# A change to a kernel

A Trainium2 kernel in raw Bass. Each change is traced through the code before it is run; then its result is given, and at the end why.

## The inputs

From the reference program:

~~~python
D_MODEL = 1024
BATCH = 1
SEQ = 1024
DEPTH = 1
DEC_BATCH = 8
DEC_SEQ = 1
PAST_LEN = 8192
PAGE_SIZE = 128
POOL_WIDTH = D_MODEL // 2
POOL_WINDOWS = (2, 4, 8, 16)
N_POOL_GROUPS = len(POOL_WINDOWS)
POOL_GROUP_DIM = POOL_WIDTH // N_POOL_GROUPS
POOL_STATE_LEN = max(POOL_WINDOWS) - 1
N_HEADS = 8
QK_NOPE_DIM = 64
QK_ROPE_DIM = 32
QK_HEAD_DIM = QK_NOPE_DIM + QK_ROPE_DIM
V_HEAD_DIM = 64
MLA_WIDTH = N_HEADS * V_HEAD_DIM
Q_LORA_RANK = 384
KV_LORA_RANK = 256
MIX_WIDTH = POOL_WIDTH + MLA_WIDTH
IN_WIDTH = POOL_WIDTH + Q_LORA_RANK + KV_LORA_RANK + QK_ROPE_DIM
D_FF = 2816
CONV_WIDTH = 3
CONV_STATE_LEN = CONV_WIDTH - 1
ROPE_BASE = 10000.0
RMS_EPS = 1e-6
Q_BLOCK = 128
kernel_name = "hymba_pool_mla_convffn_step"
~~~

The reference program's inputs, by name, type and shape:

~~~text
x_prompt: float32 [1, 1024, 1024]
x_sample: float32 [8, 1, 1024]
cache_ckv: float32 [1, 640, 128, 256]
cache_kpe: float32 [1, 640, 128, 32]
state_pool: float32 [1, 8, 15, 512]
state_conv: float32 [1, 8, 2, 2816]
page_table: int32 [8, 64]
g_mix: float32 [1, 1024]
w_in: float32 [1, 1024, 1184]
g_q_a: float32 [1, 384]
w_uq: float32 [1, 384, 768]
g_qn: float32 [1, 80]
g_kv_a: float32 [1, 256]
w_uk: float32 [1, 256, 8, 64]
g_kn: float32 [1, 80]
w_uv: float32 [1, 256, 8, 64]
w_pool: float32 [1, 4, 128, 128]
s_pool: float32 [1, 512]
g_out: float32 [1, 1024]
w_o: float32 [1, 1024, 1024]
g_ffn: float32 [1, 1024]
w_gate: float32 [1, 1024, 2816]
w_up: float32 [1, 1024, 2816]
conv_w: float32 [1, 3, 2816]
conv_b: float32 [1, 2816]
w_down: float32 [1, 2816, 1024]
~~~

## The kernel

This version passes the check below. Parts that the changes do not touch are left out, as marked.

~~~python
from contextlib import ExitStack
import math
import numpy as np
import concourse.bass as bass
from concourse import mybir
F32 = mybir.dt.float32
F32R = mybir.dt.float32r
I32 = mybir.dt.int32
ALU = mybir.AluOpType
ACT = mybir.ActivationFunctionType
AX = mybir.AxisListType
P = 128
D = 1024
DC = D // P
SEQ = 1024
NB = 8
PAST = 8192
PAGE = 128
TOK = SEQ + NB
NT = SEQ // P + 1
PT = NT - 1
# ... lines 22 to 24 left out
NH, DN, DR, DV = 8, 64, 32, 64
DH = DN + DR
HR = DR // 2
RQ = 384
# ... lines 29 to 33 left out
EPS = 1e-6
# ... lines 35 to 61 left out
    def sem(self, name):
        return SEMAPHORES.alloc(self.nc, f"{self.tag}_{name}")
POST = [(0, 1, 0) for _ in range(NT)]
class Steps:
    def __init__(self, eng, sem, base=None):
        self.eng, self.sem, self.n, self.base = eng, sem, 0, base
# ... lines 68 to 77 left out
def newton_rsqrt(dve, step, out, mean, guess, tmp):
    step(dve.tensor_tensor(tmp, guess, guess, ALU.mult))
    step(dve.tensor_tensor(tmp, tmp, mean, ALU.mult))
    step(dve.tensor_scalar(tmp, tmp, -0.5, 1.5, ALU.mult, ALU.add))
    return dve.tensor_tensor(out, tmp, guess, ALU.mult)
def inputs_and_heads(nc, io, keep):
    ORDER = [0, 1, PT, *range(2, PT)]
# ... lines 85 to 88 left out
    pos = keep.pos = {i: n for n, i in enumerate(ORDER)}
    group = lambda g: (slice(32 * g, 32 * g + NB), slice(g * GW, (g + 1) * GW))
    with ExitStack() as stack:
# ... lines 92 to 113 left out
        rot = c.sb("rot", [P, 4, HR])
# ... lines 115 to 133 left out
        keep.counts = c.at("counts", [P, 4, 16], F32, free_raw + 4480)
        averaged, counts_in = keep.averaged, keep.counts_in = c.sem("averaged"), c.sem("counts_in")
        w_in = [c.sem(f"w_in{n}") for n in range(DC)]
        s_in, s_guessed, s_normed, s_turned, s_scaled, s_projected, s_kept = (
# ... lines 138 to 150 left out
        projected = c.sem("projected")
        squared, gl_done = c.sem("squared"), c.sem("gl_done")
        u_out = c.sem("u_out")
        cq_normed, ckv_normed, kpe_out = c.sem("cq_normed"), c.sem("ckv_normed"), c.sem("kpe_out")
        roped = c.sem("roped")
        stored_kv = [c.sem(f"stored_kv{n}") for n in range(2)]
        stored_u, stored_pe, copied = c.sem("stored_u"), c.sem("stored_pe"), c.sem("copied")
        state_in, state_turned, state_kept = c.sem("state_in"), c.sem("state_turned"), c.sem("state_kept")
        keep.projected, keep.u_out, keep.kpe_out, keep.state_kept = projected, u_out, kpe_out, state_kept
        keep.u_kept, keep.q_kept, keep.kv_kept, keep.w_kv_in = u_kept, q_kept, kv_kept, w_kv_in
        keep.q_turned, keep.kv_turned, keep.stored_kv = q_turned, kv_turned, stored_kv
        keep.roped, keep.w_lo_done, keep.pages_in = roped, w_lo_done, pages_in
# ... lines 163 to 222 left out
        def _(act):
# ... lines 224 to 236 left out
            def keep_sample():
                act.wait_ge(s_projected, 1)
                for g in range(GROUPS):
                    rows, cols = group(g)
# ... lines 241 to 297 left out
            def kept_latents(n):
                i, bq, bk = ORDER[n], POST[n][1], POST[n][2]
                cols = slice(i * P, (i + 1) * P)
# ... lines 301 to 348 left out
        def _(pe):
# ... lines 350 to 372 left out
            def sample_part(k):
# ... lines 374 to 378 left out
                for g in range(GROUPS):
                    rows, cols = group(g)
# ... lines 381 to 384 left out
            def post_unit(n, which):
                bank = POST[n][which]
# ... lines 387 to 430 left out
            for i in range(2, PT):
                pe.wait_ge(kpe_out, pos[i - 2] + 1)
                pe.wait_ge(u_out, pos[i - 2] + 1)
# ... lines 434 to 454 left out
        def _(dve):
            step = Steps(dve, dve_step)
            nc.vector.memset(eps[:], EPS).then_inc(eps_set, 1)
# ... lines 458 to 465 left out
            def norm_sample():
                at = slice(PT, NT)
                dve.wait_ge(s_guessed, 1)
# ... lines 469 to 471 left out
            def scale_sample():
                dve.wait_ge(s_turned, 1)
                nc.vector.tensor_tensor(sT[:], tr[:, 0, 0:DC * NB].rearrange("p (c t) -> p c t", t=NB),
                                        g_mix[:].unsqueeze(2).to_broadcast([P, DC, NB]), ALU.mult).then_inc(s_scaled, 1)
            def lo(n):
                for half in range(2):
                    dve.wait_ge(hi_done, 2 * n + half + 1)
                    nc.vector.tensor_tensor(hT_lo[:, n % 2, 4 * half:4 * half + 4, :],
                                            tr[:, half, :].rearrange("p (c t) -> p c t", t=P),
                                            hT_hi[:, n % 2, 4 * half:4 * half + 4, :].bitcast(F32),
                                            ALU.subtract).then_inc(lo_done, 1)
            def latents(n):
# ... lines 484 to 509 left out
                if n >= 1:
                    dve.wait_ge(roped, n)
# ... lines 512 to 516 left out
            for k in range(DC):
                dve.wait_ge(w_hi_done, k + 1)
                dve.wait_ge(w_in[k], 16)
                nc.vector.scalar_tensor_tensor(out=w_lo[:, k, :], in0=w_raw[k], scalar=g_mix[:, k:k + 1],
                                               in1=w_hi[:, k, :].bitcast(F32), op0=ALU.mult,
                                               op1=ALU.subtract).then_inc(w_lo_done, 1)
# ... lines 523 to 547 left out
        def _(pool):
# ... lines 549 to 555 left out
            pool.dma_start(keep.cos[:], io["rope_cos"]).then_inc(const_in, 16)
            pool.dma_start(keep.sin[:], io["rope_sin"]).then_inc(const_in, 16)
            def rotate(n):
                pool.wait_ge(kpe_out, n + 1)
                a, b_ = kpe_raw[:, 0:HR], kpe_raw[:, HR:DR]
                i = ORDER[n]
                cos, sin = keep.cos[:, i, :], keep.sin[:, i, :]
# ... lines 563 to 567 left out
                nc.gpsimd.tensor_tensor(keep.kpe[:, i, HR:DR], rot[:, 2, :], rot[:, 3, :], ALU.add).then_inc(roped, 1)
# ... lines 569 to 580 left out
            def average(i):
                c0, add = HIST + i * P, ALU.add
                uT = keep.uT
                pool.wait_ge(u_kept, pos[i] + 1)
# ... lines 585 to 601 left out
            def subtract(i):
                tile = keep.uT[:, :, HIST + i * P:HIST + (i + 1) * P]
                nc.gpsimd.tensor_tensor(tile, mean, tile, ALU.subtract).then_inc(averaged, 1)
# ... lines 605 to 616 left out
class Heads:
    HALF = 512
    def __init__(self, nc, io, keep, c, tr, out):
        self.nc, self.io, self.keep, self.T, self.out = nc, io, keep, tr, out
        self.w_uq = c.at("w_uq", [P, RQ // P, NH * DH], F32, keep.base)
# ... lines 622 to 632 left out
        self.w_pool = place("w_pool", [P, 4, P])
        self.s_pool = place("s_pool", [P, 4])
        self.g_col = place("g_col", [DH, 2])
        self.gqk_col = place("gqk_col", [DH, 1])
        self.g_row = place("g_row", [P, 2, DH])
        self.sq_q = place("sq_q", [P, NH * DH])
        self.sq_e = place("sq_e", [P, DR])
        self.k_nat = place("k_nat", [P, 2, NH, DH])
        self.sq_k = place("sq_k", [P, NH * DN])
# ... lines 642 to 646 left out
        self.mean, self.log, self.guess, self.rs = (place(n, [P, 2 * NH]) for n in ("mean", "log", "guess", "rs"))
        self.s_sum = place("s_sum", [P, 4, NB])
        self.kpe_ss = place("kpe_ss", [P, NT])
        assert at <= keep.spare_end
        self.lat_hi = [c.at("lat_hi0", [P, 5, P], F32R, keep.mixT_at), lat_hi1]
        self.lat = keep.latT
        self.lat_lo = c.at("lat_lo", [P, 5, NT * P], F32R, keep.cqT_at)
        half = keep.mixT_at + 4 * 4 * TOK
# ... lines 655 to 660 stand in the diff
        self.consts, self.w_uq_in = c.sem("consts"), c.sem("w_uq_in")
        self.w_split = c.sem("w_split")
        self.w_halved = c.sem("w_halved")
        self.lat_hi_done, self.lat_lo_done = c.sem("lat_hi_done"), c.sem("lat_lo_done")
        self.projected, self.units, self.unit_out = c.sem("projected"), c.sem("units"), c.sem("unit_out")
        self.squared, self.summed, self.guessed = c.sem("squared"), c.sem("summed"), c.sem("guessed")
# ... lines 667 to 683 stand in the diff
    def K(self, i):
        return self.out[:, (i + 1) % 2, 0, :]
    def load_queries(self, sp):
        sp.dma_start(self.w_uq[:], self.io["w_uq"][0].rearrange("(c p) n -> p c n", p=P)).then_inc(self.w_uq_in, 16)
    def sync(self, sp):
        nc, io, keep, consts = self.nc, self.io, self.keep, self.consts
        col = lambda ap, a, n: ap[0, a:a + n].rearrange("(p o) -> p o", o=1)
        sp.wait_ge(keep.projected, PT)
        with nc.allow_non_contiguous_dma(reason="gains as columns, a few hundred values"):
            for j, name in enumerate(("g_qn", "g_kn")):
                sp.dma_start(self.g_col[0:DN + HR, j:j + 1], col(io[name], 0, DN + HR)).then_inc(consts, 16)
                sp.dma_start(self.g_col[DN + HR:DH, j:j + 1], col(io[name], DN, HR)).then_inc(consts, 16)
            sp.dma_start(self.s_pool[:], io["s_pool"][0].rearrange("(g p) -> p g", p=P)).then_inc(consts, 16)
        sp.dma_start(self.w_pool[:], io["w_pool"][0].rearrange("g c d -> c g d")).then_inc(consts, 16)
        for j, name in enumerate(("g_qn", "g_kn")):
            sp.dma_start(self.g_row[:, j, 0:DN + HR], row_broadcast(io[name], DN + HR)).then_inc(consts, 16)
        sp.dma_start(keep.causal[:], io["causal"]).then_inc(keep.mask_in, 16)
    def project_first(self, pe, between):
        nc, keep, w_uk, w_uq = self.nc, self.keep, self.keep.w_uk, self.w_uq
        cols, Q, K, G = slice(0, P), self.Q(0), self.K(0), 4 * DH
        for sem in (keep.u_out, keep.kpe_out, keep.q_kept, keep.kv_kept):
            pe.wait_ge(sem, NT - 1)
        pe.wait_ge(keep.w_kv_in, 32)
        for k in range(2):
            nc.tensor.matmul(K, keep.ckvT[:, k, cols], w_uk[:, k, :], start=(k == 0), stop=(k == 1))
        between()
        pe.wait_ge(self.w_uq_in, 16)
        for k in range(RQ // P):
# ... lines 712 to 722 stand in the diff
            pe.wait_ge(self.k_ready, i - 1)
        pe.wait_ge(self.lat_lo_done, i)
        self.latent_product(self.K(i), i, 0)
    def project_queries(self, pe, i, k):
        nc, cols, Q, G = self.nc, slice(i * P, (i + 1) * P), self.Q(i), 4 * DH
        h, l = self.lat_hi[i % 2], self.lat_lo
        if i == 1:
            pe.wait_ge(self.w_split, 2 + k)
        for n in range(3):
            for g in range(2):
                w = self.uq_lo[:, k, g * G:(g + 1) * G] if n == 1 else self.uq_hi[2 * k + g]
                last = nc.tensor.matmul(Q[:, g, 0:G], l[:, k, cols] if n == 2 else h[:, k, :], w,
                                        start=(k == 0 and n == 0), stop=(k == 2 and n == 2))
        if k == RQ // P - 1:
            last.then_inc(self.projected, 1)
    def latent_product(self, out, i, which):
        nc, cols, h, l = self.nc, slice(i * P, (i + 1) * P), self.lat_hi[i % 2], self.lat_lo
        hi, lo = self.u_hi[which], self.u_lo[which]
        for k in range(2):
            for n, (a, w) in enumerate(((h[:, 3 + k, :], hi), (h[:, 3 + k, :], lo), (l[:, 3 + k, cols], hi))):
                last = nc.tensor.matmul(out, a, w[:, k, :], start=(k == 0 and n == 0), stop=(k == 1 and n == 2))
        return last
    def tensor(self, pe):
        nc, keep, T, number, units = self.nc, self.keep, self.T, self.number, self.units
        dT, w_pool = keep.uT, self.w_pool
        def bank(n):
            if n >= 2:
                pe.wait_ge(self.unit_out, n - 1)
            else:
                for sem in (keep.u_kept, keep.q_kept, keep.kv_kept):
                    pe.wait_ge(sem, NT)
            return T[:, n % 2, :]
        def values(i):
            t = bank(number[i, 0])
            if i == 0:
                for k in range(2):
                    last = nc.tensor.matmul(t, keep.ckvT[:, k, 0:P], keep.w_uv[:, k, :], start=(k == 0), stop=(k == 1))
            else:
                if i == 1:
                    pe.wait_ge(self.w_split, 2 + RQ // P)
                last = self.latent_product(t, i, 1)
            last.then_inc(units, 1)
        def turn(i, u):
            t = bank(number[i, u])
            src = (self.k_nat if u < 3 else self.q_nat)[:, i % 2]
            if u == 1:
                pe.wait_ge(self.k_ready, i + 1)
            if u == 3:
                pe.wait_ge(self.rotated, i + 1)
            for j in range(4):
                last = nc.tensor.transpose(t[0:DH, j * P:(j + 1) * P], src[:, 4 * ((u - 1) % 2) + j, :],
                                           keep.ident[:])
            last.then_inc(units, 1)
        def pooled(g, j):
            pe.wait_ge(self.averaged, PT)
            nc.tensor.matmul(bank(number["y", g, j])[:, 0:self.HALF], w_pool[:, g, :],
                             dT[:, g, HIST + j * self.HALF:HIST + (j + 1) * self.HALF],
                             start=True, stop=True).then_inc(units, 1)
        self.project_keys(pe, 1)
# ... lines 782 to 813 stand in the diff
    def queries_hi(self, act):
        nc, G = self.nc, 4 * DH
        act.wait_ge(self.w_uq_in, 16)
        for k in range(RQ // P):
            for g in range(2):
                nc.scalar.activation(self.uq_hi[2 * k + g], self.w_uq[:, k, g * G:(g + 1) * G], ACT.Copy)\
                  .then_inc(self.w_halved, 1)
    def latents_hi(self, act, i):
        for sem in (self.keep.q_kept, self.keep.kv_kept):
            act.wait_ge(sem, self.keep.pos[i] + 1)
        if i >= 3:
            act.wait_ge(self.units, self.number[i - 2, 0] + 1)
            act.wait_ge(self.projected, i - 1)
        self.nc.scalar.activation(self.lat_hi[i % 2][:], self.lat[:, :, i * P:(i + 1) * P], ACT.Copy)\
          .then_inc(self.lat_hi_done, 1)
    def scalar(self, act, keep_last_u, keep_last_latents):
        nc, keep, T, number = self.nc, self.keep, self.T, self.number
        sq_q, sq_k, sq_e, kpe_ss, s_pool = self.sq_q, self.sq_k, self.sq_e, self.kpe_ss, self.s_pool
        step = Steps(act, self.act_step)
        def squares(i):
            act.wait_ge(self.projected, i + 1)
            if i >= 1:
                act.wait_ge(self.summed, i)
            nc.scalar.activation(sq_q[:].rearrange("p (g n) -> p g n", g=2), self.Q(i)[:, :, 0:4 * DH], ACT.Square)
            nc.scalar.activation(sq_k[:], self.K(i), ACT.Square)
            if i >= 1:
                act.wait_ge(self.squared, i)
            act.wait_ge(keep.roped, keep.pos[i] + 1)
            nc.scalar.activation(sq_e[:], keep.kpe[:, i, :], ACT.Square,
                                 accum_out=kpe_ss[:, i:i + 1]).then_inc(self.squared, 1)
        def guesses(i):
            act.wait_ge(self.summed, i + 1)
            if i >= 1:
                act.wait_ge(self.k_ready, i)
            step(nc.scalar.activation(self.log[:], self.mean[:], ACT.Ln))
            nc.scalar.activation(self.guess[:], self.log[:], ACT.Exp, scale=-0.5).then_inc(self.guessed, 1)
        def keep_units(i, us):
            for u in us:
                n = number[i, u]
                act.wait_ge(self.units, n + 1)
                t = T[:, n % 2, :]
                heads = t[0:DH, :].rearrange("p (h t) -> p h t", t=P)
                hs = slice(4 * ((u - 1) % 2), 4 * ((u - 1) % 2) + 4)
                cols = slice(i * P, (i + 1) * P)
                if u == 0:
                    nc.scalar.activation(keep.v[:, i, :], t[:, :], ACT.Copy).then_inc(self.unit_out, 1)
                elif u < 3:
                    nc.scalar.activation(keep.kT[:, hs, cols], heads, ACT.Copy).then_inc(self.unit_out, 1)
                else:
                    if i == 0 and u == 3:
                        act.wait_ge(self.gains, 1)
                    nc.scalar.activation(keep.qT[:, hs, cols], heads, ACT.Copy,
                                         scale=self.gqk_col[:]).then_inc(self.unit_out, 1)
# ... lines 867 to 872 stand in the diff
        guesses(0)
        def keep_pooled(g, j):
            n = number["y", g, j]
# ... lines 876 to 907 stand in the diff
        self.nc.vector.tensor_tensor(self.u_lo[0][:], self.u_raw[0][:], self.u_hi[0][:].bitcast(F32), ALU.subtract)\
          .then_inc(self.w_split, 1)
    def queries_lo(self, dve):
        nc = self.nc
        G = 4 * DH
        for k in range(RQ // P):
            for g in range(2):
                dve.wait_ge(self.w_halved, 2 * k + g + 2)
                last = nc.vector.tensor_tensor(self.uq_lo[:, k, g * G:(g + 1) * G], self.w_uq[:, k, g * G:(g + 1) * G],
                                               self.uq_hi[2 * k + g].bitcast(F32), ALU.subtract)
            last.then_inc(self.w_split, 1)
    def latents_lo(self, dve, i):
        dve.wait_ge(self.lat_hi_done, i)
        cols = slice(i * P, (i + 1) * P)
        self.nc.vector.tensor_tensor(self.lat_lo[:, :, cols], self.lat[:, :, cols], self.lat_hi[i % 2][:].bitcast(F32),
                                     ALU.subtract).then_inc(self.lat_lo_done, 1)
    def vector(self, dve):
        nc, keep = self.nc, self.keep
        sq_q, sq_k, kpe_ss, ss, mean, log, guess, rs = (self.sq_q, self.sq_k, self.kpe_ss, self.ss, self.mean, self.log,
                                                        self.guess, self.rs)
        g_row, q_nat, k_nat, s_sum = self.g_row, self.q_nat, self.k_nat, self.s_sum
        step = Steps(dve, self.dve_step)
# ... lines 930 to 935 left out
        def columns():
            dve.wait_ge(self.consts, 16 * self.NCONST)
            nc.vector.scalar_tensor_tensor(out=self.gqk_col[:], in0=self.g_col[:, 0:1], scalar=SCALE,
                                           in1=self.g_col[:, 1:2], op0=ALU.mult, op1=ALU.mult).then_inc(self.gains, 1)
        def values_lo():
            dve.wait_ge(self.w_halved, 2 + RQ // P * 2)
            nc.vector.tensor_tensor(self.u_lo[1][:], self.u_raw[1][:], self.u_hi[1][:].bitcast(F32), ALU.subtract)\
              .then_inc(self.w_split, 1)
        def sums(i):
            dve.wait_ge(self.squared, i + 1)
# ... lines 946 to 948 left out
            nc.vector.tensor_scalar(mean[:], ss[:].rearrange("p a h -> p (a h)"), 1.0 / DH, EPS,
                                    ALU.mult, ALU.add).then_inc(self.summed, 1)
        def scale_heads(i):
            b = i % 2
            dve.wait_ge(self.guessed, i + 1)
            dve.wait_ge(self.summed, i + 1)
            step(newton_rsqrt(nc.vector, step, rs[:], mean[:], guess[:], log[:]))
            if i >= 2:
                dve.wait_ge(self.units, self.number[i - 2, 4] + 1)
# ... lines 958 to 962 left out
            Q, K = self.Q(i), self.K(i)
            if i == 1:
                dve.wait_ge(keep.roped, NT)
            rq = rs[:, 0:NH].unsqueeze(2).to_broadcast([P, NH, DH])
            rk = rs[:, NH:2 * NH].unsqueeze(2)
            nc.vector.tensor_tensor(k_nat[:, b, :, 0:DN], K.rearrange("p (h d) -> p h d", d=DN),
                                    rk.to_broadcast([P, NH, DN]), ALU.mult)
            nc.vector.tensor_tensor(k_nat[:, b, :, DN:DH], keep.kpe[:, i:i + 1, :].to_broadcast([P, NH, DR]),
                                    rk.to_broadcast([P, NH, DR]), ALU.mult).then_inc(self.k_ready, 1)
            for g in range(2):
                last = nc.vector.tensor_tensor(q_nat[:, b, 4 * g:4 * g + 4, :],
                                               Q[:, g, 0:4 * DH].rearrange("p (h d) -> p h d", d=DH),
                                               rq[:, 4 * g:4 * g + 4, :], ALU.mult)
            last.then_inc(self.q_scaled, 1)
        def sample_windows():
            dve.wait_ge(keep.state_kept, 1)
            dve.wait_ge(keep.u_kept, NT)
            for g, w in enumerate(WINDOWS):
                last = nc.vector.tensor_reduce(s_sum[:, g, :], keep.usT[:, g, :, HIST + 1 - w:HIST + 1], AX.X, ALU.add)
            step(last)
            for g, w in enumerate(WINDOWS):
# ... lines 984 to 1012 stand in the diff
        def rotate(i):
            pool.wait_ge(self.q_scaled, i + 1)
            a, b_ = q_nat[:, i % 2, :, DN:DN + HR], q_nat[:, i % 2, :, DN + HR:DH]
            cos = keep.cos[:, i:i + 1, :].to_broadcast([P, NH, HR])
            sin = keep.sin[:, i:i + 1, :].to_broadcast([P, NH, HR])
            nc.gpsimd.tensor_tensor(rot[:, 0], a, cos, ALU.mult)
            nc.gpsimd.tensor_tensor(rot[:, 1], b_, sin, ALU.mult)
            nc.gpsimd.tensor_tensor(rot[:, 2], b_, cos, ALU.mult)
            step(nc.gpsimd.tensor_tensor(rot[:, 3], a, sin, ALU.mult))
# ... lines 1022 to 1029 stand in the diff
        c = Ctx(nc, stack, "at")
        causal = keep.causal
        probs = c.sb("probs", [P, 4 * 512])
        pT = c.sb("pT", [P, 2, 2, SEQ])
        nmax = c.sb("nmax", [P, 4])
        total = c.sb("total", [P, 4])
        inv = c.sb("inv", [P, 4])
        S = c.ps("S", [P, 4 * 512])
        T = c.ps("T", [P, 2, 512])
# ... lines 1039 to 1055 left out
        start, before, holder, at = [], [], [-1] * 4, 0
# ... lines 1057 to 1070 left out
        units, first_unit, end_unit, normed_at, number = [], [], [], [], {}
# ... lines 1072 to 1083 left out
        def _(sp):
            sp.dma_start(keep.mixed_dram[:, 0:4, :], keep.mixT[:, 0:4, :]).then_inc(keep.mixed_stored, 16)
            for hp in range(NH // 2):
                sp.wait_ge(out_kept, PT * (hp + 1))
                sp.dma_start(keep.mixed_dram[:, 4 + hp, 0:SEQ], keep.mixT[:, 4 + hp, 0:SEQ]).then_inc(keep.mixed_stored, 16)
        @block.gpsimd
        def _(pool):
# ... lines 1091 to 1096 left out
            pool.dma_start(keep.q_dram.rearrange("b (h d) -> b h d", h=NH), keep.q_s[:, :, DN:DH]).then_inc(q_stored, 16)
# ... lines 1098 to 1123 left out
            pool.dma_start(keep.w_mirror, row_broadcast(keep.w_dram[0:1, :], NH * DN)).then_inc(row_in, 16)
# ... lines 1125 to 1127 left out
            pool.wait_ge(kept, number["a", 3] + 1)
# ... lines 1129 to 1143 left out
        def _(pe):
# ... lines 1145 to 1154 left out
            def prepare(u):
# ... lines 1156 to 1168 left out
                else:
                    pe.wait_ge(kept, number["q", 0] + 1)
# ... lines 1171 to 1175 left out
            def turn(n):
                for u in range(first_unit[n], end_unit[n]):
                    _, a, m = units[u]
                    pe.wait_ge(normed, normed_at[u])
                    if u >= 2:
                        pe.wait_ge(kept, u - 1)
                    for j in range(m):
                        last = nc.tensor.transpose(T[:, u % 2, j * P:(j + 1) * P],
                                                   probs[:, span(n, (a + j) * P, (a + j + 1) * P)], keep.ident[:])
                    last.then_inc(turned, 1)
# ... lines 1186 to 1212 left out
        def _(dve):
            step = Steps(dve, reflect_step)
            def reflect(part):
# ... lines 1216 to 1228 left out
                else:
                    nc.vector.tensor_reduce(keep.mirror[:, SQUARE, :], keep.w_row, AX.X, ALU.add).then_inc(reflected, 1)
# ... lines 1231 to 1262 left out
        def _(act):
            def exp(n):
# ... lines 1265 to 1268 left out
                b, cols = slice(n % 4, n % 4 + 1), span(n, 0, (i + 1) * P)
# ... lines 1270 to 1359 left out
def cache_and_merge(nc, io, keep):
    START, PACE = 36, 7
    with ExitStack() as stack:
        c = Ctx(nc, stack, "ca")
        slot_in = keep.slot_in
        lat, kpe = keep.lat, keep.kpe_ring
# ... lines 1366 to 1384 left out
        small = split + 8 * D
# ... lines 1386 to 1395 left out
        raw, rot, ss = (cells[:, :, cut[n]:cut[n + 1]].rearrange("p a (t h) -> p a t h", h=NH) for n in range(3))
# ... lines 1397 to 1415 left out
        spare = kpe_sq[:].rearrange("p k d -> p (k d)")
# ... lines 1417 to 1420 left out
        s_mean, s_log, s_guess, r_s = (spare[:, 2 * DC * NB + 2 * NB * n:2 * DC * NB + 2 * NB * (n + 1)] for n in range(4))
# ... lines 1422 to 1426 left out
        KS = banks[:, 0:4, :].rearrange("p (t a) n -> p t a n", a=2)
        KK, SQ = KS[:, :, 0, :], KS[:, :, 1, :]
        TT, KP, CT = banks[:, 4:6, :], banks[:, 6, :], banks[:, 7, :]
        topT, spread = CT[0:NH, RK:RK + P], CT[:, RK + P:RK + P + NH]
        OUT, T = KS, TT
# ... lines 1432 to 1440 left out
        keyed, squared, summed, scored = c.sem("keyed"), c.sem("squared"), c.sem("summed"), c.sem("scored")
# ... lines 1442 to 1481 left out
        keep.half_done, keep.h_lo_done, keep.x1_half, keep.x1_stored = half_done, h_lo_done, x1_half, stored
        keep.tiles_stored = [16 * len(range(n, NT, XS)) for n in range(XS)]
# ... lines 1484 to 1561 left out
        def sequences(eng, body, last=None):
# ... lines 1563 to 1665 left out
        def _(pe):
            def chunk_in(par, r, n):
                pe.wait_ge(slot_in[par * CHUNKS + n], r * 32 + 32)
            def turn(par, b, r, n):
                if n % 4 == 0:
                    chunk_in(par, r, n // 4)
                if n >= 2 or b > 0:
                    pe.wait_ge(lo_done, b * PAIRS + n - 1)
                for t in range(2):
                    for ck in range(2):
                        k = (2 * n + t) % 8
                        src = lat[par][n // 4][:, k * RK + ck * P:k * RK + (ck + 1) * P]
                        last = nc.tensor.transpose(TT[:, n % 2, (2 * t + ck) * P:(2 * t + ck + 1) * P], src,
                                                   keep.ident[:])
                last.then_inc(turned, 1)
# ... lines 1681 to 1770 left out
            def project_decode():
# ... lines 1772 to 1776 left out
                for n, (k, w) in enumerate(terms):
                    for g in range(QUARTERS):
                        rows, cols = quarter(g)
# ... lines 1780 to 1842 left out
        def _(act):
# ... lines 1844 to 1872 left out
            def split_w_o(j):
# ... lines 1874 to 1877 left out
                nc.scalar.activation(w_o_hi[:, k, g * 512:(g + 1) * 512], w_raw[g][:], ACT.Copy,
                                     scale=keep.g_out[:, k:k + 1]).then_inc(w_o_hi_done, 1)
# ... lines 1880 to 1930 left out
            def squares(par, b, n):
                for t in range(2):
                    act.wait_ge(keyed, b * TILES + 2 * n + t + 1)
                    if n >= 1 or b > 0:
                        act.wait_ge(summed, b * TILES + 2 * n + t - 1)
                    nc.scalar.activation(SQ[:, t, :], KK[:, t, :], ACT.Square).then_inc(squared, 1)
                    nc.scalar.activation(raw[:, par, 2 * n + t, :], KK[:, t, :].rearrange("p (h d) -> p h d", d=DN)[:, :, 0],
                                         ACT.Copy).then_inc(scored, 1)
# ... lines 1939 to 1985 left out
        def _(dve):
# ... lines 1987 to 2091 left out
            def add_decode():
# ... lines 2093 to 2095 left out
                for g in range(QUARTERS):
                    rows, cols = quarter(g)
# ... lines 2098 to 2221 left out
        self.nc, self.io, self.keep = nc, io, keep
        at, newc_size = keep.after_uv, (4 * FC * (2 + NB) + 31) // 32 * 32
        self.free = at + newc_size + 4 * FC * TOK
        keep.newc = c.at("newc", [P, FC, 2 + NB], F32, at)
        keep.gT = c.at("gT", [P, FC, TOK], F32, at + newc_size)
# ... lines 2227 to 2242 left out
        self.T = keep.banks[:, 3, 0:FC * 20].rearrange("p (f n) -> p f n", f=FC)
# ... lines 2244 to 2252 left out
        keep.down_in = [c.sem(f"down_in{n}") for n in range(2)]
        keep.mlp = self
# ... lines 2255 to 2263 left out
        io, keep, rows = self.io, self.keep, self.rows
# ... lines 2265 to 2276 left out
        nc, keep, GU = self.nc, self.keep, (self.G, self.U)
# ... lines 2278 to 2313 left out
        nc, keep = self.nc, self.keep
# ... lines 2315 to 2317 left out
        for sem, n in zip(keep.x1_stored, keep.tiles_stored):
# ... lines 2319 to 2340 left out
        nc, keep = self.nc, self.keep
# ... lines 2342 to 2345 left out
        for sem, n in zip(keep.x1_stored, keep.tiles_stored):
# ... lines 2347 to 2408 left out
class Down:
# ... lines 2410 to 2420 left out
        self.nc, self.io, self.keep = nc, io, keep
# ... lines 2422 to 2439 left out
        self.T = [banks[:, a, :] for a in (0, 1)]
# ... lines 2441 to 2458 left out
    def sync(self, sp):
# ... lines 2460 to 2470 left out
        for h in range(2):
            sp.wait_ge(self.added, PT + 1 + h)
            cols = slice(h * 512, (h + 1) * 512)
# ... lines 2474 to 2476 left out
    def gpsimd(self, pool):
        io, keep, y, y_s, RUNS = self.io, self.keep, self.y, self.y_s, self.RUNS
        self.tokens_lo(pool)
        def load_x(q):
# ... lines 2481 to 2490 left out
            if q == self.DECODE:
                pool.wait_ge(self.y_s_set, 1)
                for n in range(self.QUARTERS):
                    rows, cols = self.quarter(n)
# ... lines 2495 to 2503 left out
        for q in range(self.PASSES):
# ... lines 2505 to 2507 left out
            if q == self.DECODE + 1:
                pool.wait_ge(self.added_s, 1)
                for n in range(self.QUARTERS):
                    rows, cols = self.quarter(n)
# ... lines 2512 to 2516 left out
    def tensor(self, pe):
        nc, keep, mlp, RUNS, GROUP = self.nc, self.keep, self.keep.mlp, self.RUNS, self.GROUP
# ... lines 2519 to 2528 left out
        def decode(m, f):
# ... lines 2530 to 2532 left out
            for n in range(self.QUARTERS):
                rows, cols = self.quarter(n)
# ... lines 2535 to 2571 left out
        nc, keep = self.nc, self.keep
# ... lines 2573 to 2583 left out
        nc, keep = self.nc, self.keep
# ... lines 2585 to 2595 left out
        nc, keep, wide = self.nc, self.keep, slice(0, self.TILE3 * P)
# ... lines 2597 to 2609 left out
        nc, keep = self.nc, self.keep
# ... lines 2611 to 2665 left out
        keep = Keep()
        SEMAPHORES.taken = []
        keep.slot_in = [nc.alloc_semaphore(f"keep_slot_in{n}") for n in range(2 * CHUNKS)]
        keep.mixed_stored = nc.alloc_semaphore("keep_mixed_stored")
        keep.mixed_dram = nc.dram_tensor("mixed_scratch", (P, MIX // P, TOK), F32, kind="Internal").ap()
        keep.w_dram = nc.dram_tensor("mirror_scratch", (NB, NH * DN), F32, kind="Internal").ap()
        keep.coef_dram = nc.dram_tensor("coef_scratch", (NB, NH), F32, kind="Internal").ap()
        keep.q_dram = nc.dram_tensor("rotary_scratch", (NB, NH * DR), F32, kind="Internal").ap()
        keep.x_dram = nc.dram_tensor("x_scratch", (NT, P, D), F32, kind="Internal").ap()
        keep.ident = c.sb("ident", [P, P])
        keep.ones = c.sb("ones", [P, P])
        keep.sub_row = c.sb("sub_row", [P, 1])
        keep.fold = c.sb("fold", [P, NH])
        keep.own = c.sb("own", [NB, NB, NH])
        keep.g_out = c.sb("g_out", [P, DC])
        keep.total = c.sb("total", [P, NB, NH])
        keep.ctx = c.sb("ctx", [P, NB, RK])
        keep.q_s = keep.ctx[0:NB].rearrange("p b c -> p (b c)")[:, NH * DH:2 * NH * DH].rearrange("p (h d) -> p h d", h=NH)
        rows = keep.ctx[0:NB].rearrange("p b c -> p (b c)")
        keep.v_row = rows[:, 0:NH * DN].rearrange("p (h d) -> p h d", h=NH)
        keep.mirror = rows[:, NH * DN:NH * DN + 11 * NH].rearrange("p (n h) -> p n h", h=NH)
        keep.scratch = rows[:, NH * DN + 11 * NH:NH * DN + 11 * NH + 2 * NB * NH]
        keep.w_row = rows[:, 2 * NH * DH:2 * NH * DH + NH * DN].rearrange("p (h d) -> p h d", h=NH)
        keep.w_uv = c.sb("w_uv", [P, RK // P, NH * DV])
        keep.w_mirror = keep.w_uv[:, 1, :]
        keep.after_uv = nc.sbuf_base
        keep.gate_raw = keep.w_uv[:].rearrange("p c (a n) -> p (c a) n", n=P)
        keep.down_raw = keep.ctx[:].rearrange("p (t a) c -> p t (a c)", t=2)
        with ExitStack() as attention:
            c = Ctx(nc, attention, "attn")
            keep.w_uk = c.sb("w_uk", [P, RK // P, NH * DN])
            keep.s_own = c.sb("s_own", [NB, NH])
# ... lines 2698 to 2709 left out
                keep.cos = c.sb("cos", [P, NT, HR])
                keep.sin = c.sb("sin", [P, NT, HR])
                keep.kpe = c.sb("kpe", [P, NT, DR])
# ... lines 2713 to 2720 left out
                    keep.latT = c.sb("latT", [P, (RQ + RK) // P, NT * P])
# ... lines 2722 to 2756 left out
def constants():
    pos = np.zeros((NT, P), np.float32)
    pos[:PT] = np.arange(SEQ, dtype=np.float32).reshape(PT, P)
    pos[PT] = PAST
# ... lines 2761 to 2790 left out
~~~

## The check

Each version is built for the chip and then run in the instruction-level simulator with its race detector on. The run must end, and the outputs must be finite and agree with the reference within bounds. A version can fail by a data race, a semaphore race, a deadlock, NaN or inf, wrong values, a read of memory that it has not written, or a refusal by the build. The simulator fills memory that was never written with NaN and refuses most reads of bytes that still belong to an earlier tile. The race detector takes semaphore waits and drains, with what follows from them, as order. Queue order serves between TensorE's matmuls and transposes, except in the row-tile case below; on another engine it does not order a compute instruction's write after an earlier compute instruction's read, whatever the distance. It also counts as data races, when nothing orders them, two engines on one PSUM bank and 32-partition quadrant, reads included; two matmuls from different row tiles of one tiling mode into one bank and quadrant; and two Pool instructions in which different Q7 cores both read or both write the same 16 partitions, the cores being counted from each operand's start partition. A wait on an engine's compute instruction covers its earlier compute instructions. Most reads of SBUF or PSUM bytes last written under another tensor's name are refused, padding included.

## Change 1, to the kernel above

~~~diff
--- before.py
+++ after.py
@@ -655,6 +655,15 @@
         self.u_hi = [c.at(f"{n}_hi", [P, RK // P, NH * DN], F32R, half + 8 * D * i) for i, n in enumerate(("uk", "uv"))]
         self.u_lo = [c.at(f"{n}_lo", [P, RK // P, NH * DN], F32R, half + 8 * D * i + 4 * D) for i, n in enumerate(("uk", "uv"))]
         self.u_raw = [keep.w_uk, keep.w_uv]
+        self.s_raw = keep.latT[:, 0:4, SEQ:SEQ + DH]
+        self.s_q, self.s_k = self.s_raw[:, 0:2, :], self.s_raw[:, 2:4, :]
+        small = keep.latT[:, 4, SEQ:SEQ + 32]
+        self.s_ss, self.s_mean, self.s_log, self.s_guess, self.s_rs = (small[:, 4 * n:4 * n + 4] for n in range(5))
+        self.s_score = small[:, 20:22]
+        spare = keep.mixT[:, 3, :]
+        self.s_sq = spare[:, 0:4 * DH].rearrange("p (n d) -> p n d", n=4)
+        self.s_rot = spare[:, 4 * DH:4 * DH + 8 * HR].rearrange("p (n h d) -> p n h d", n=4, h=2)
+        self.s_prod = spare[:, 4 * DH + 8 * HR:6 * DH + 8 * HR].rearrange("p (h d) -> p h d", h=2)
         spare, q_size = keep.ctx[:].rearrange("p b c -> p (b c)"), 2 * NH * DH
         self.q_nat = spare[:, 0:q_size].rearrange("p (n h d) -> p n h d", n=2, h=NH)
         self.rot = spare[:, q_size:q_size + 4 * NH * HR].rearrange("p (n h d) -> p n h d", n=4, h=NH)
@@ -667,17 +676,18 @@
         self.q_scaled, self.k_ready, self.rotated = c.sem("q_scaled"), c.sem("k_ready"), c.sem("rotated")
         self.act_step, self.dve_step, self.pool_step = c.sem("act_step"), c.sem("dve_step"), c.sem("pool_step")
         self.gains = c.sem("gains")
+        self.s_copied, self.s_kpe, self.s_squared, self.s_summed, self.s_guessed, self.s_scaled = (
+            c.sem(f"s_{n}") for n in ("copied", "kpe_spread", "squared", "summed", "head_guess", "head_scaled"))
+        self.s_rotated, self.s_multiplied = c.sem("s_rotated"), c.sem("s_multiplied")
         self.averaged, self.sample_d = keep.averaged, c.sem("sample_d")
         self.NCONST = 8
         keep.mask_in = c.sem("mask_in")
-        pooled = [("y", g, j) for g in range(4) for j in range(2)]
         units = [(0, 0)]
-        for i in range(1, NT):
-            units += [(min(i, PT - 1), 0)] * (i != PT - 1) + [(i - 1, 1), (i - 1, 2)]
-            between = pooled[0:2] if i == NT - 1 else []
-            for u in (3, 4):
-                units += between[u - 3:u - 2] + [(i - 1, u)]
-        units += pooled[2:] + [("y", 0, 2)]
+        for i in range(1, PT - 1):
+            units += [(i, 0)] + [(i - 1, u) for u in (1, 2, 3, 4)]
+        a, b = PT - 2, PT - 1
+        units += [(b, 0), (a, 1), ("y", 0, 0), (a, 2), ("y", 0, 1), (a, 3), ("y", 1, 0), (a, 4), ("y", 0, 2), ("y", 1, 1)]
+        units += [(b, 1), ("y", 2, 0), (b, 2), ("y", 2, 1), ("y", 3, 0), (b, 3), (b, 4), ("y", 3, 1)]
         self.number = {unit: n for n, unit in enumerate(units)}
     def Q(self, i):
         return self.out[:, (i + 1) % 2, 1:3, :]
@@ -712,11 +722,32 @@
             for g in range(2):
                 last = nc.tensor.matmul(Q[:, g, 0:G], keep.cqT[:, k, cols], w_uq[:, k, g * G:(g + 1) * G],
                                         start=(k == 0), stop=(k == 2))
+        last = self.keys_sample()
         last.then_inc(self.projected, 1)
+    def S_K(self):
+        return self.out[:, 1, 1, 4 * DH:4 * DH + 2 * DN]
+    def S_Q(self):
+        return self.out[:, 0, 1:3, 4 * DH:4 * DH + DH]
+    def keys_sample(self):
+        nc, keep, cols = self.nc, self.keep, slice(SEQ, SEQ + 32)
+        for k in range(2):
+            for g in range(4):
+                last = nc.tensor.matmul(self.S_K()[32 * g:32 * g + 32, :], keep.ckvT[:, k, cols],
+                                        keep.w_uk[:, k, 2 * g * DN:2 * (g + 1) * DN], start=(k == 0), stop=(k == 1))
+        return last
+    def queries_sample(self):
+        nc, keep, cols = self.nc, self.keep, slice(SEQ, SEQ + 32)
+        for e in range(2):
+            for k in range(RQ // P):
+                for g in range(4):
+                    h = 2 * g + e
+                    nc.tensor.matmul(self.S_Q()[32 * g:32 * g + 32, e, :], keep.cqT[:, k, cols],
+                                     self.w_uq[:, k, h * DH:(h + 1) * DH], start=(k == 0), stop=(k == 2))
     def project_keys(self, pe, i):
         if i == 1:
             pe.wait_ge(self.keep.u_out, NT)
             pe.wait_ge(self.keep.kpe_out, NT)
+            self.queries_sample()
             pe.wait_ge(self.w_split, 1)
         else:
             pe.wait_ge(self.q_scaled, i - 1)
@@ -782,32 +813,42 @@
         for k in range(RQ // P):
             self.project_queries(pe, 1, k)
         values(0)
-        for i in range(1, NT):
-            if i != PT - 1:
-                values(min(i, PT - 1))
+        for i in range(1, PT - 1):
+            values(i)
             turn(i - 1, 1)
-            if i + 1 < NT:
-                self.project_keys(pe, i + 1)
+            self.project_keys(pe, i + 1)
             turn(i - 1, 2)
-            if i + 1 < NT:
-                self.project_queries(pe, i + 1, 0)
-                turn(i - 1, 3)
-                self.project_queries(pe, i + 1, 1)
-                turn(i - 1, 4)
-                self.project_queries(pe, i + 1, 2)
+            self.project_queries(pe, i + 1, 0)
+            turn(i - 1, 3)
+            self.project_queries(pe, i + 1, 1)
+            turn(i - 1, 4)
+            self.project_queries(pe, i + 1, 2)
+        def pooled_sample():
+            pe.wait_ge(self.sample_d, 1)
+            t = bank(number["y", 0, 2])
+            for g in range(4):
+                last = nc.tensor.matmul(t[:, g * NB:(g + 1) * NB], w_pool[:, g, :], self.s_sum[:, g, :], start=True,
+                                        stop=True)
+            last.then_inc(units, 1)
+        values(PT - 1)
         pe.wait_ge(self.consts, 16 * self.NCONST)
+        turn(PT - 2, 1)
         pooled(0, 0)
-        turn(NT - 2, 3)
+        turn(PT - 2, 2)
         pooled(0, 1)
-        turn(NT - 2, 4)
-        for g in range(1, 4):
-            for j in range(2):
-                pooled(g, j)
-        pe.wait_ge(self.sample_d, 1)
-        t = bank(number["y", 0, 2])
-        for g in range(4):
-            last = nc.tensor.matmul(t[:, g * NB:(g + 1) * NB], w_pool[:, g, :], self.s_sum[:, g, :], start=True, stop=True)
-        last.then_inc(units, 1)
+        turn(PT - 2, 3)
+        pooled(1, 0)
+        turn(PT - 2, 4)
+        pooled_sample()
+        pooled(1, 1)
+        turn(PT - 1, 1)
+        pooled(2, 0)
+        turn(PT - 1, 2)
+        pooled(2, 1)
+        pooled(3, 0)
+        turn(PT - 1, 3)
+        turn(PT - 1, 4)
+        pooled(3, 1)
     def keys_hi(self, act):
         act.wait_ge(self.keep.w_kv_in, 32)
         self.nc.scalar.activation(self.u_hi[0][:], self.u_raw[0][:], ACT.Copy).then_inc(self.w_halved, 1)
@@ -867,6 +908,8 @@
         keep_last_u()
         self.queries_hi(act)
         squares(0)
+        nc.scalar.activation(self.s_k[:, :, 0:DN], self.S_K().rearrange("p (h d) -> p h d", h=2), ACT.Copy)\
+          .then_inc(self.s_copied, 1)
         nc.scalar.activation(self.u_hi[1][:], self.u_raw[1][:], ACT.Copy).then_inc(self.w_halved, 1)
         keep_last_latents()
         self.latents_hi(act, 2)
@@ -876,32 +919,59 @@
             act.wait_ge(self.units, n + 1)
             nc.scalar.activation(keep.mixT[:, g, j * self.HALF:(j + 1) * self.HALF], T[:, n % 2, 0:self.HALF], ACT.Copy,
                                  scale=s_pool[:, g:g + 1]).then_inc(self.unit_out, 1)
-        for i in range(1, NT):
+        def keep_pooled_sample():
+            n = number["y", 0, 2]
+            act.wait_ge(self.units, n + 1)
+            for g in range(4):
+                last = nc.scalar.activation(keep.mixT[:, g, SEQ:TOK], T[:, n % 2, g * NB:(g + 1) * NB], ACT.Copy,
+                                            scale=s_pool[:, g:g + 1])
+            last.then_inc(self.unit_out, 1)
+        def square_sample():
+            act.wait_ge(self.s_copied, 2)
+            act.wait_ge(self.s_kpe, 1)
+            nc.scalar.activation(self.s_sq, self.s_raw, ACT.Square).then_inc(self.s_squared, 1)
+        def guess_sample():
+            act.wait_ge(self.s_summed, 1)
+            step(nc.scalar.activation(self.s_log, self.s_mean, ACT.Ln))
+            nc.scalar.activation(self.s_guess, self.s_log, ACT.Exp, scale=-0.5).then_inc(self.s_guessed, 1)
+        for i in range(1, PT - 1):
             squares(i)
             if i == 1:
+                nc.scalar.activation(self.s_q, self.S_Q(), ACT.Copy).then_inc(self.s_copied, 1)
                 keep_units(0, (0,))
                 act.wait_ge(self.averaged, PT)
-            if i != PT - 1:
-                keep_units(min(i, PT - 1), (0,))
+            keep_units(i, (0,))
             keep_units(i - 1, (1,))
-            if i + 2 < NT:
+            if i + 2 < PT:
                 self.latents_hi(act, i + 2)
             guesses(i)
             keep_units(i - 1, (2,))
-            for u in (3, 4):
-                if i == NT - 1:
-                    act.wait_ge(self.consts, 16 * self.NCONST)
-                    keep_pooled(0, u - 3)
-                keep_units(i - 1, (u,))
-        for g in range(1, 4):
-            for j in range(2):
-                keep_pooled(g, j)
-        n = number["y", 0, 2]
-        act.wait_ge(self.units, n + 1)
-        for g in range(4):
-            last = nc.scalar.activation(keep.mixT[:, g, SEQ:TOK], T[:, n % 2, g * NB:(g + 1) * NB], ACT.Copy,
-                                        scale=s_pool[:, g:g + 1])
-        last.then_inc(self.unit_out, 1)
+            if i == 3:
+                square_sample()
+            if i == 4:
+                guess_sample()
+            keep_units(i - 1, (3, 4))
+        squares(PT - 1)
+        keep_units(PT - 1, (0,))
+        keep_units(PT - 2, (1,))
+        act.wait_ge(self.consts, 16 * self.NCONST)
+        keep_pooled(0, 0)
+        guesses(PT - 1)
+        keep_units(PT - 2, (2,))
+        keep_pooled(0, 1)
+        keep_units(PT - 2, (3,))
+        keep_pooled(1, 0)
+        keep_units(PT - 2, (4,))
+        keep_pooled_sample()
+        keep_pooled(1, 1)
+        keep_units(PT - 1, (1,))
+        keep_pooled(2, 0)
+        keep_units(PT - 1, (2,))
+        keep_pooled(2, 1)
+        act.wait_ge(self.s_multiplied, 1)
+        keep_pooled(3, 0)
+        keep_units(PT - 1, (3, 4))
+        keep_pooled(3, 1)
     def keys_lo(self, dve):
         self.latents_lo(dve, 1)
         dve.wait_ge(self.w_halved, 1)
@@ -984,29 +1054,55 @@
                 last = nc.vector.scalar_tensor_tensor(out=s_sum[:, g, :], in0=s_sum[:, g, :], scalar=1.0 / w,
                                                       in1=keep.usT[:, g, :, HIST], op0=ALU.mult, op1=ALU.subtract)
             last.then_inc(self.sample_d, 1)
+        def spread_sample():
+            dve.wait_ge(self.projected, 2)
+            dve.wait_ge(keep.roped, keep.pos[PT] + 1)
+            for g in range(4):
+                last = nc.vector.tensor_copy(self.s_k[32 * g:32 * g + 32, :, DN:DH],
+                                             keep.kpe[0:32, PT:PT + 1, :].to_broadcast([32, 2, DR]))
+            last.then_inc(self.s_kpe, 1)
+        def sum_sample():
+            dve.wait_ge(self.s_squared, 1)
+            step(nc.vector.tensor_reduce(self.s_ss, self.s_sq, AX.X, ALU.add))
+            nc.vector.tensor_scalar(self.s_mean, self.s_ss, 1.0 / DH, EPS, ALU.mult, ALU.add).then_inc(self.s_summed, 1)
+        def scale_sample():
+            dve.wait_ge(self.s_guessed, 1)
+            step(newton_rsqrt(nc.vector, step, self.s_rs, self.s_mean, self.s_guess, self.s_log))
+            nc.vector.tensor_tensor(self.s_raw, self.s_raw, self.s_rs.unsqueeze(2).to_broadcast([P, 4, DH]), ALU.mult)\
+              .then_inc(self.s_scaled, 1)
+        def score_sample():
+            dve.wait_ge(self.s_rotated, 1)
+            step(nc.vector.tensor_tensor(self.s_q, self.s_q, g_row[:, 0:1, :].to_broadcast([P, 2, DH]), ALU.mult))
+            step(nc.vector.tensor_tensor(self.s_prod, self.s_q, self.s_k, ALU.mult))
+            step(nc.vector.tensor_reduce(self.s_score, self.s_prod, AX.X, ALU.add))
+            for g in range(4):
+                last = nc.vector.tensor_copy(keep.s_own[:, 2 * g:2 * g + 2], self.s_score[32 * g:32 * g + NB])
+            last.then_inc(self.s_multiplied, 1)
         self.queries_lo(dve)
-        for i in range(NT):
+        for i in range(PT):
             sums(i)
             if i == 0:
                 values_lo()
             scale_heads(i)
-            if i + 2 < NT:
+            if i + 2 < PT:
                 self.latents_lo(dve, i + 2)
             if i == 0:
                 columns()
+            if i == 1:
+                spread_sample()
             if i == 2:
                 sample_windows()
             if i == 3:
                 rows()
-        b = PT % 2
-        prod = sq_q[0:NB, :].rearrange("p (h d) -> p h d", h=NH)
-        dve.wait_ge(self.rotated, NT)
-        dve.wait_ge(self.k_ready, NT)
+                sum_sample()
+            if i == 4:
+                scale_sample()
+            if i == 6:
+                score_sample()
+        dve.wait_ge(self.rotated, PT)
         dve.wait_ge(self.units, self.number[PT - 1, 4] + 1)
-        step(nc.vector.tensor_tensor(keep.q_s[:], q_nat[0:NB, b], g_row[0:NB, 0:1, :].to_broadcast([NB, NH, DH]),
-                                     ALU.mult))
-        step(nc.vector.tensor_tensor(prod, keep.q_s[:], k_nat[0:NB, b], ALU.mult))
-        step(nc.vector.tensor_reduce(keep.s_own[:], prod, AX.X, ALU.add))
+        for g in range(4):
+            nc.vector.tensor_copy(keep.q_s[:, 2 * g:2 * g + 2, :], self.s_q[32 * g:32 * g + NB])
     def gpsimd(self, pool):
         nc, keep, q_nat, rot = self.nc, self.keep, self.q_nat, self.rot
         step = Steps(pool, self.pool_step)
@@ -1022,8 +1118,20 @@
             nc.gpsimd.tensor_tensor(a, rot[:, 0], rot[:, 1], ALU.subtract)
             nc.gpsimd.tensor_tensor(b_, rot[:, 2], rot[:, 3], ALU.add).then_inc(self.rotated, 1)
             pool.wait_ge(self.rotated, i + 1)
-        for i in range(NT):
+        def rotate_sample():
+            pool.wait_ge(self.s_scaled, 1)
+            a, b_, rot = self.s_q[:, :, DN:DN + HR], self.s_q[:, :, DN + HR:DH], self.s_rot
+            cos, sin = (t[:, PT:PT + 1, :].to_broadcast([P, 2, HR]) for t in (keep.cos, keep.sin))
+            nc.gpsimd.tensor_tensor(rot[:, 0], a, cos, ALU.mult)
+            nc.gpsimd.tensor_tensor(rot[:, 1], b_, sin, ALU.mult)
+            nc.gpsimd.tensor_tensor(rot[:, 2], b_, cos, ALU.mult)
+            step(nc.gpsimd.tensor_tensor(rot[:, 3], a, sin, ALU.mult))
+            nc.gpsimd.tensor_tensor(a, rot[:, 0], rot[:, 1], ALU.subtract)
+            nc.gpsimd.tensor_tensor(b_, rot[:, 2], rot[:, 3], ALU.add).then_inc(self.s_rotated, 1)
+        for i in range(PT):
             rotate(i)
+            if i == 5:
+                rotate_sample()
 BIG, NONE, SIGN, SQUARE, LOG, GUESS, NORM, ARM, STEP, BETA, COEF = range(11)
 def attend_prompt(nc, io, keep):
     with ExitStack() as stack:
~~~

### Trace

1. Hunks in the diff's order.
- `__init__`, buffers: `s_raw` is `latT` chunks 0 to 3, columns 1024 to 1119. `s_q` is chunks 0 and 1, `s_k` chunks 2 and 3. `small` is chunk 4, columns 1024 to 1055. `s_sq`, `s_rot` and `s_prod` lie in `mixT` chunk 3.
- `__init__`, rest: eight new semaphores and a new `units` order.
- `project_first`: `keys_sample()` is added, and the `projected` increment moves to its last matmul. `queries_sample()` is added at `project_keys(1)`.
- `tensor`: the ninth tile is dropped, pooled units are interleaved, and the sample unit moves.
- `scalar`: copies of S_K and S_Q, `square_sample`, `guess_sample`, new tail order.
- `vector`: spread, sum, scale, score, and copies to `q_s`; loops end at PT = 8.
- `gpsimd`: `rotate_sample` after `rotate(5)`.

2. Unit order on PE against `units` and ACT. For i = 1..6 the list gives (i,0), (i-1,1..4). PE does `values(i)`, then turns 1 to 4. ACT does `keep_units(i,(0,))`, (1,), (2,), (3,4). The tail of the list is (7,0), (6,1), y00, (6,2), y01, (6,3), y10, (6,4), y02, y11, (7,1), y20, (7,2), y21, y30, (7,3), (7,4), y31. PE and ACT both list these 18 in that order. Bank reuse through `unit_out >= n-1` holds.

3. PSUM of `keys_sample`. Q(0) is `out[:, 1, 1:3, 0:384]` and S_K is `out[:, 1, 1, 384:512]`, which shares a bank with Q(0). Does `start=True` spoil Q(0)? Its accumulation ended at k = 2 and only bits are cleared, not data, as the Trainium skill's PSUM page states. Each g has its own 32-partition quadrant, so k = 1 accumulates correctly. Contraction spans all 128 rows, so these are column tiles, not row tiles.

4. PSUM of `queries_sample`. S_Q is `out[:, 0, 1:3, 384:480]`, in the banks of Q(1). Its e = 0 and e = 1 groups end before `project_queries(1)` sets `start`, and the later start leaves the S_Q data in place. The banks' earlier readers for the last input tile are partly in lines left out; `u_out >= NT` and `kpe_out >= NT` are waited on just above.

5. ACT and DVE on one bank. ACT reads S_K after `squares(0)` has raised `squared`. Can DVE read Q(0) meanwhile? `scale_heads(0)` waits `guessed >= 1`, which `guesses(0)` gives later on ACT, after the S_K copy. For S_Q the copy follows `squares(1)` and `guesses(1)` follows it, so `guessed >= 2` covers it. PE rewrites the pairs only after `q_scaled` 1 and 2. No bank conflict here.

6. Who else uses the bytes of `s_k`? The first write is on ACT, right after `squares(0)`: `nc.scalar.activation(self.s_k[:, :, 0:DN], self.S_K()...`. It writes `latT` chunks 2 and 3, columns 1024 to 1087, on all partitions.

`latT` has (384+256)/128 = 5 chunks. `latent_product` takes ckv from `h[:, 3 + k, :]` and `project_queries` takes cq from `h[:, k, :]`, where `lat_hi` is a copy of `latT` in chunk order. So cq is chunks 0 to 2 and ckv is chunks 3 and 4. `latents_hi` guards `latT` with `q_kept` and `kv_kept`, the semaphores that guard `keep.cqT` and `keep.ckvT` in `project_first`. The line defining `cqT` is left out; these printed lines point to `cqT` being `latT[:, 0:3]` and `ckvT` being `latT[:, 3:5]`.

Under that layout chunk 3 is `ckvT` chunk 0, last needed by `keys_sample`, which `projected >= 1` covers. Chunk 2 is `cqT` chunk 2.

7. Who reads `cqT` chunk 2 at columns 1024 to 1055? `queries_sample` does, at k = 2: `keep.cqT[:, k, cols]` with `cols = slice(SEQ, SEQ + 32)`, eight matmuls over e and g. It runs in `project_keys(1)`, after the matmul that raises `projected` to 1.

The ACT copy waits, through `squares(0)`, on `projected >= 1` and `roped >= 1`. The first is reached before `queries_sample` is issued. `summed` and `squared` are waited on only for i >= 1. `queries_hi` waits for a DMA. `keep_last_u()` is in lines left out, but by its name it concerns the input phase's last transpose, which precedes `tensor`.

Could PE's own waits order its read first? They make PE later: it needs `u_out >= NT` and `kpe_out >= NT` before it reads. Nothing printed makes ACT wait for those matmuls; their first completion signal is `projected` = 2, and ACT waits for 2 only in `squares(1)`, well after this copy.

So an ACT write and PE reads of the same bytes are unordered. If ACT wins, the sample's queries also use keys in place of latents.

8. Is `spread_sample` in the same position? It begins with `dve.wait_ge(self.projected, 2)` and writes columns 1088 to 1119. That wait covers `queries_sample`, and the S_K copy has no counterpart. The S_Q copy into chunks 0 and 1 follows `squares(1)`, which waits `projected >= 2`, so it is ordered.

9. Remaining sample chain. ACT square waits `s_copied` 2 and `s_kpe` 1; both columns ranges of `s_raw` are then written on all 128 partitions, since each quadrant receives 32 rows. Sum at DVE i = 3, guess at ACT i = 4, scale at DVE i = 4, rotate after Pool `rotate(5)`, score at DVE i = 6: each wait is met by an earlier part of the chain, so no cycle appears. Steps between dependent DVE operations carry `step`.

10. `mixT` chunk 3. The scratch ends at column 384+128+192 = 704. `keep_pooled(3, 0)` writes columns 0 to 511 after `s_multiplied`; `keep_pooled(3, 1)` comes later. The sample columns 1024 to 1031 are disjoint. Whether `uq_hi` also lies there is in lines left out.

11. `q_s`. It occupies the b = 1 half of `q_nat` on partitions 0 to 7. DVE waits `rotated >= 8` and the unit (7,4), so the last readers are done. The partition moves from 32g are on quadrant boundaries.

12. Weighing. The fault met first is step 7: ACT overwrites `cqT` chunk 2, sample columns, while `queries_sample` may still be reading it. It rests on `cqT` being a view of `latT`, which the chunk indices and shared semaphores support. The missing order does not depend on timing, so the race detector should report it. The forecast is a data race.

Verdict before the run: it fails with a data race (chance of passing: 20 in 100).

### Result

The version failed with a data race.

~~~text
RaceCondition: Single-core race (core 0)
READ(mid_latT) without proper synchronization with prior op WRITE(mid_latT) which is Activation instruction #147, but this READ is only synchronized with Activation instructions through #137.
Prior Instruction I-483 : ACT Activation out=[dt.float32@mid_latT_set+3328:[[5760, 128], [1152, 2], [1, 64]]] in=[dt.float32@in_out_set+2432:[[3072, 128], [1, 128]], 0, 1, 0] func=ActivationFunctionType.Copy  update:S[hd_s_copied]++1
Current Instruction I-1700 :  PE Matmult out=[dt.float32@in_out_set+896:[[3072, 32], [1, 96]]] in=[dt.float32@hd_w_uq_59_set+1536:[[2304, 128], [1, 96]], dt.float32@mid_latT_set+3328:[[5760, 128], [1, 32]]] start_tensor_calc=False stop_tensor_calc=True tile_size=(128, 32) tile_position=(0, 0) 
~~~

## Trying a fix

Step 7 found this: the message pairs ACT's S_K copy, which raises `s_copied`, with a PE matmul of `queries_sample`. Offset 3328 = 2 * 1152 + 1024 is `latT` chunk 2 in both. `s_k` must avoid `cqT`: shifting `s_raw` one chunk uses only latents already covered by `projected >= 1`, without another wait.

~~~diff
--- before.py
+++ after.py
@@ -656,7 +656,7 @@
         self.u_lo = [c.at(f"{n}_lo", [P, RK // P, NH * DN], F32R, half + 8 * D * i + 4 * D) for i, n in enumerate(("uk", "uv"))]
         self.u_raw = [keep.w_uk, keep.w_uv]
-        self.s_raw = keep.latT[:, 0:4, SEQ:SEQ + DH]
+        self.s_raw = keep.latT[:, 1:5, SEQ:SEQ + DH]
         self.s_q, self.s_k = self.s_raw[:, 0:2, :], self.s_raw[:, 2:4, :]
-        small = keep.latT[:, 4, SEQ:SEQ + 32]
+        small = keep.latT[:, 0, SEQ:SEQ + 32]
         self.s_ss, self.s_mean, self.s_log, self.s_guess, self.s_rs = (small[:, 4 * n:4 * n + 4] for n in range(5))
         self.s_score = small[:, 20:22]
~~~

`s_k` becomes chunks 3 and 4, last read by `keys_sample` before `projected` reaches 1. `s_q`, in chunks 1 and 2, and `small`, in chunk 0, are written only after `projected` 2 and so after `queries_sample`. The total of five chunks is unchanged. The risk is an omitted reader of chunk 4, or a second overlap in the left-out placement of `uq_hi` or `uq_lo`. A pass is more likely than not. Chance of passing: 77 in 100.

The patched version passed the check.

The pass confirms that the shifted views remove the reported race and show no second fault in the simulator; the patched version was not run on a chip. The patch cures the fault: it adds no wait and gives up no part of the change. The sentence that the shift "uses only latents already covered by `projected >= 1`" holds for `s_k` alone: `s_q` and `small` lie on latents that `queries_sample` reads, and `projected` 2 covers those. The two edits were tested only together. The feared overlaps with the left-out placement of `uq_hi` and `uq_lo`, or with a left-out reader of chunk 4, did not show.

## Why change 1 failed

A write over an operand needs an order after that operand's last read. A signal raised by a matmul earlier than the reading one gives none. The rule comes from the check's race detector. Before the change nothing in `Heads` copied key values into `latT`.

A chip could be harmed: the Trainium skill's architecture overview calls unsynchronised access to the same memory a real hazard, and queries would take key values. The failing version was not run on a chip.

The trace in hindsight. The forecast made before the first run was right, by the true cause. Step 7 decided it.

One false detail, in step 7: "ACT waits for 2 only in `squares(1)`". `latents_hi(act, 3)` also waits `projected, i - 1` = 2; it comes after the copy, so nothing changes.

Steps 6 and 7 rested on the left-out line that defines `cqT`; the message settles it for chunk 2, since the matmul reads `mid_latT` there. Step 7 also judged `keep_last_u()` by its name; the message settles that no sufficient order came from it. Steps 4 and 10 left doubts about earlier bank readers and `uq_hi`; the pass of the patched version shows no fault there in the simulator.

To carry over. When scratch is placed on an operand that a matmul still reads, check chunk by chunk that the semaphore ahead of the first write is raised at or after that matmul, not merely by an earlier one.
